# A change to a kernel

A Trainium2 kernel in Tile. Each change is traced through the code before it is run; then its result is given, and at the end why.

## The inputs

From the reference program:

~~~python
D_MODEL = 1024
BATCH = 1
SEQ = 256
DEPTH = 2
CHUNK = 64
Q_BLOCK = 128
D_MIX = D_MODEL
LRU_WIDTH = D_MIX // 2
LRU_BLOCKS = 8
LRU_BLOCK_W = LRU_WIDTH // LRU_BLOCKS
CONV_W = 4
RG_C = 8.0
ATTN_WIDTH = D_MIX - LRU_WIDTH
DIFF_HEADS = 4
DIFF_VDIM = ATTN_WIDTH // DIFF_HEADS
DIFF_DH = DIFF_VDIM // 2
ROPE_THETA = 10000.0
D_IN = 2 * LRU_WIDTH + 3 * ATTN_WIDTH
D_FF = 3 * D_MODEL
N_EXPERTS = 8
TOP_K = 2
N_DENSE = (DEPTH + 1) // 2
N_MOE = DEPTH // 2
EPS = 1e-6
MAX_OFFSET_CHUNKS = 64
kernel_name = 'hybrid_rglru_diffattn_moe_adaln'
~~~

The reference program's inputs, by name, type and shape:

~~~text
x: float32 [1, 256, 1024]
c: float32 [1, 1024]
positions: int32 [1, 256]
ada_w: float32 [2, 1024, 6144]
ada_b: float32 [2, 6144]
ln1_g: float32 [2, 1024]
ln2_g: float32 [2, 1024]
w_in: float32 [2, 1024, 2560]
conv_w: float32 [2, 4, 512]
conv_b: float32 [2, 512]
gate_a_w: float32 [2, 8, 64, 64]
gate_a_b: float32 [2, 512]
gate_x_w: float32 [2, 8, 64, 64]
gate_x_b: float32 [2, 512]
lru_lambda: float32 [2, 512]
lam_q1: float32 [2, 64]
lam_k1: float32 [2, 64]
lam_q2: float32 [2, 64]
lam_k2: float32 [2, 64]
subln_g: float32 [2, 128]
w_out: float32 [2, 1024, 1024]
ffn_w_gate: float32 [1, 1024, 3072]
ffn_w_up: float32 [1, 1024, 3072]
ffn_w_down: float32 [1, 3072, 1024]
moe_router: float32 [1, 1024, 8]
moe_w_gate: float32 [1, 8, 1024, 3072]
moe_w_up: float32 [1, 8, 1024, 3072]
moe_w_down: float32 [1, 8, 3072, 1024]
final_g: float32 [1024]
~~~

## The kernel

This version passes the check below. Parts that the changes do not touch are left out, as marked.

~~~python
import math
from contextlib import ExitStack
import numpy as np
import concourse.bass as bass
import concourse.tile as tile
from concourse import mybir
F32 = mybir.dt.float32
F32R = mybir.dt.float32r
I32 = mybir.dt.int32
U32 = mybir.dt.uint32
AF = mybir.ActivationFunctionType
ALU = mybir.AluOpType
AX = mybir.AxisListType
PSUM = bass.MemoryType.PSUM
P = 128
D = 1024
S = 256
NT = S // P
NK = D // P
L = 2
H = 4
NE = 8
DFF = 3072
NU = DFF // 512
EPS = 1e-6
SCALE = 64 ** -0.5
LINIT = [0.8 - 0.6 * math.exp(-0.3 * l) for l in range(L)]
RAW_BUFS = 10
RAW = 2048
PIECE = 1024
SPLIT_BUFS = 4
AHEAD = 3
# ... lines 33 to 38 stand in the diff
WARM = {"start": [0, 1, 3], "ffn": [1, 4, 7], "mix": [3, 3, 1], "logits": [0, 0], "rank": [3, 2]}
GATE2 = 11
ORDER = 'cst x a posc a inv par w a a w a a pos w a lam a w'
QPOS = 0
ONE = 4
START0 = [0, 2, 0, 2, 0, 2, 0, 0, 0]
ADA1 = [5, 1, 2]
SHORT = 48
# ... lines 47 to 54 stand in the diff
        self.ctx, self.tc, self.nc, self.a = ctx, tc, tc.nc, a
        ctx.enter_context(tc.manual_schedule())
        self.const = ctx.enter_context(tc.tile_pool(name="const", bufs=1))
        self.core = ctx.enter_context(tc.tile_pool(name="core", bufs=1))
        self.rawp = ctx.enter_context(tc.tile_pool(name="rawp", bufs=RAW_BUFS))
        self.whp = ctx.enter_context(tc.tile_pool(name="whp", bufs=SPLIT_BUFS))
# ... lines 61 to 66 stand in the diff
        self.limit = self.first = 1 << 30
# ... lines 68 to 74 stand in the diff
        return t
    def fetch(self):
        i, e = next((i, e) for i, e in enumerate(self.stream) if e[1] is None)
        i -= self.first
# ... lines 79 to 90 stand in the diff
        self.spos += 1
        if self.stream[c][1] is None:
            self.fetch()
        raw = self.stream[c][1][h // PIECE]
        wh = self.whp.tile([P, PIECE], F32R, tag="wh", name="wh")
        wl = self.wlp.tile([P, PIECE], F32R, tag="wl", name="wl")
        nc.scalar.activation(wh, raw, AF.Copy)
        self.rests.append(lambda: nc.vector.tensor_tensor(wl, raw, wh.bitcast(F32), op=ALU.subtract))
        self.ready.append((wh, wl))
        if whole:
            self.split_rest()
    def split_rest(self):
        if self.rests:
            self.rests.pop(0)()
    def quarter(self, n):
        self.tick()
        self.refill()
        return self.piece(n)
# ... lines 109 to 115 stand in the diff
            ps = self.psum.tile([P, P], F32, tag="warm", name="warm")
        for _ in range(n):
            self.nc.tensor.matmul(ps, lhsT=self.ones, rhs=self.ones, start=True, stop=True)
    def after(self, n, fn):
        self.later.append([n, fn])
    def tick(self):
        for e in self.later:
            e[0] -= 1
        due = [e for e in self.later if e[0] <= 0]
        self.later = [e for e in self.later if e[0] > 0]
        for e in due:
            e[1]()
    def flush(self):
        while self.later:
            self.tick()
    def mm3(self, out, xh, xl, wh, wl, start, stop, w_stationary=False):
        mm = self.nc.tensor.matmul
        if w_stationary:
            mm(out, lhsT=wh, rhs=xh, start=start, stop=False)
            mm(out, lhsT=wh, rhs=xl, start=False, stop=False)
            mm(out, lhsT=wl, rhs=xh, start=False, stop=stop)
        else:
            mm(out, lhsT=xh, rhs=wh, start=start, stop=False)
            mm(out, lhsT=xh, rhs=wl, start=False, stop=False)
            mm(out, lhsT=xl, rhs=wh, start=False, stop=stop)
    def setup(self):
        nc, a, const = self.nc, self.a, self.const
        cst = const.tile([P, C_N], F32, name="cst")
# ... lines 144 to 147 left out
        work = self.work
# ... lines 149 to 157 left out
        posc = posc.bitcast(I32)
        dma = nc.sync.dma_start
        dma(ccol, a["ccol"])
        self.ones = const.tile([P, P], F32, name="ones")
        nc.gpsimd.memset(self.ones, 1.0)
        self.csil = const.tile([P, NK], F32, name="csil")
        nc.scalar.activation(self.csil, ccol, AF.Silu)
        first = [a["ada"][0, 0, q, h] for q in range(4) for h in range(2)]
        self.ahead = []
        for what in ORDER.split():
            if what == "a":
                self.ahead.append(self.load(first[len(self.ahead)]))
            elif what == "w":
                self.fetch()
            else:
                dma({"x": self.x, "cst": cst, "par": par, "pos": pos, "lam": lam, "posc": posc, "inv": inv}[what], a[what])
        self.rows = [self.mod_row(0, 0), None, None]
        self.ident = cst[:, C_ID:C_ID + P]
# ... lines 176 to 181 stand in the diff
        for t in range(NT):
            nc.vector.tensor_scalar(ang[:, t * 32:t * 32 + 32], inv, posf[:, t:t + 1], None, op0=ALU.mult)
        magic = 12582912.0
        self.sincos = self.pre.tile([P, 2, NT * 32], F32, name="sincos")
        for i in range(2):
            nc.vector.tensor_scalar(turn, ang, 1.0 / (2 * math.pi), 0.25 * i, op0=ALU.mult, op1=ALU.add)
            nc.vector.tensor_scalar(turn, turn, magic, None, op0=ALU.add)
            nc.vector.tensor_scalar(turn, turn, magic, None, op0=ALU.subtract)
            c1 = 6.28125
            c2 = float(np.float32(round((2 * math.pi - c1) * 2 ** 20) / 2 ** 20))
            c3 = 2 * math.pi - c1 - c2
            nc.vector.scalar_tensor_tensor(red, turn, -c1, ang, op0=ALU.mult, op1=ALU.add)
            nc.vector.scalar_tensor_tensor(red, turn, -c2, red, op0=ALU.mult, op1=ALU.add)
            nc.vector.scalar_tensor_tensor(red, turn, -c3, red, op0=ALU.mult, op1=ALU.add)
            if i:
                nc.vector.tensor_scalar(red, red, math.pi / 2, None, op0=ALU.add)
# ... lines 198 to 210 left out
        nc.vector.tensor_reduce(dots, pr, axis=AX.X, op=ALU.add)
# ... lines 212 to 216 left out
        nc.scalar.activation(u, ab, AF.Exp, scale=-1.0)
# ... lines 218 to 250 left out
        ps = self.psum.tile([P, 512], F32, tag="ada", name="adaps")
# ... lines 252 to 257 left out
        nc.vector.tensor_tensor(row, ps, row, op=ALU.add)
# ... lines 259 to 261 left out
        ps = self.psum.tile([P, 256], F32, tag=bank, name="adaps")
# ... lines 263 to 272 left out
    def ada_sums(self, l, g, half, acc):
        nc = self.nc
        for i in range(NK if half is None else 4):
            raw = self.load(self.a["ada"][l, g, i // 2 + (0 if half is None else 2 * half), i % 2])
            for j in range(2):
                src = raw[:, j * 1024:(j + 1) * 1024]
# ... lines 279 to 281 left out
    def ada_bias(self, l, g, half, n, tag):
        acc = self.work.tile([P, 4 * n], F32, tag=tag, name="sums")
        self.nc.gpsimd.memset(acc, 0.0)
        cols = slice(0, n) if half is None else slice(half * n, half * n + n)
# ... lines 286 to 289 left out
        ps = self.psum.tile([P, n], F32, tag=bank, name="adaps")
# ... lines 291 to 312 left out
        cp = self.psum.tile([P, 4], F32, tag="tr", name="colps")
# ... lines 314 to 322 left out
        cp = self.psum.tile([P, 2, 4], F32, tag="tr", name="colps")
# ... lines 324 to 333 left out
    def mod_cols(self, row, w, name):
        nc = self.nc
        cp = self.psum.tile([P, 4, 4], F32, tag="tr", name="colps")
        for q in range(4):
            nc.tensor.matmul(cp[:, q, :], lhsT=row[:, q * P:(q + 1) * P], rhs=self.sel, start=True, stop=True)
        cols = self.small.tile([P, 2, 4], F32, tag=name, name=name, bufs=1)
# ... lines 340 to 343 left out
        cp = self.psum.tile([P, 2, 4], F32, tag="tr", name="colps")
        for q in range(2):
            nc.tensor.matmul(cp[:, q, :], lhsT=self.rows[2][:, q * P:(q + 1) * P], rhs=self.sel, start=True, stop=True)
        g = self.small.tile([P, 4, 2], F32, tag="gain2", name="gain2", bufs=1)
        lng = self.par[:, l, Q_LN2:Q_LN2 + NK].rearrange("p (j q) -> p j q", j=4)
        nc.vector.scalar_tensor_tensor(g, cp.rearrange("p q j -> p j q"), 1.0, lng, op0=ALU.add, op1=ALU.mult)
        self.gain2 = g.rearrange("p j q -> p (j q)")
    def second_gate(self, banks="row"):
        nc = self.nc
        self.g2 = self.const.tile([P, D], F32, tag="g2", name="g2")
# ... lines 354 to 371 left out
        nc.vector.tensor_scalar(k, v.bitcast(I32), 1, None, op0=ALU.arith_shift_right)
# ... lines 373 to 375 left out
        for _ in range(3):
# ... lines 377 to 381 left out
    def sumsq(self, t, n):
        if n == 0:
            self.ss[t] = self.small.tile([P, 2], F32, tag=f"ss{t}", name="ss")
        junk = self.work.tile([P, 512], F32, tag=self.junk, name="junk", bufs=2)
        self.nc.scalar.activation(junk, self.x[:, t, n * 512:(n + 1) * 512], AF.Square,
                                  accum_out=self.ss[t][:, n:n + 1])
# ... lines 388 to 416 left out
        return self.core.tile([P, D], F32, tag="xn", name=name, bufs=2)
    def flip(self, banks, xn, t, b0):
        for n, ps in enumerate(banks):
            for i in range(2):
                b = b0 + 2 * n + i
                self.nc.tensor.transpose(ps[:, i, t * P:(t + 1) * P], xn[:, b * P:(b + 1) * P], self.ident)
# ... lines 423 to 426 left out
    def modulate(self, hh, hl, b, ps, gain, shift, one=False):
# ... lines 428 to 435 left out
    def cut(self, hi, lo, src, act=False):
        nc = self.nc
        if act:
            nc.scalar.activation(hi, src, AF.Copy)
        else:
            nc.vector.tensor_copy(hi, src)
        nc.vector.tensor_tensor(lo, src, hi.bitcast(F32), op=ALU.subtract)
# ... lines 443 to 457 left out
        wh, wl = self.quarter(2)
        mm = self.nc.tensor.matmul
        tiles = [slice(t * P, (t + 1) * P) for t in range(NT)]
# ... lines 461 to 485 left out
    def rows_by_token(self, ps, xh, xl, first, done, ahead=2):
# ... lines 487 to 509 left out
        tp = self.psum.tile([P, H, P], F32, tag="tr", name="qkT")
# ... lines 511 to 530 left out
    def lru_gates(self, l, which):
# ... lines 532 to 536 left out
        for g in range(2):
# ... lines 538 to 542 left out
            for m in range(2):
                i = 2 * g + m
                nc.scalar.activation(gt[:, i, :], ps[:, m, :], AF.Sigmoid,
                                     bias=self.par[:, l, qb + i:qb + i + 1])
# ... lines 547 to 563 left out
        nc.scalar.activation(self.th, self.th, AF.Sqrt, scale=-1.0)
# ... lines 565 to 570 left out
        for ps in yps:
# ... lines 572 to 579 left out
    def softmax(self, l, qr, kr, hp, t):
        nc = self.nc
        s = self.work.tile([P, 2, 2, S], F32, tag="sm", name="sm", bufs=3)
        ps = [self.psum.tile([P, 2, S], F32, tag="s", name="sps") for _ in range(2)]
        for g in range(2):
            for c in range(2):
                rows = slice(64 * c, 64 * c + 64)
# ... lines 587 to 592 left out
        nc.vector.tensor_reduce(mx, s, axis=AX.X, op=ALU.max, negate=True)
# ... lines 594 to 610 left out
        tp = self.psum.tile([P, 2, NT, P], F32, tag="tr", name="pT")
# ... lines 612 to 633 left out
    def heads_T(self, l, t, o, hi, lo):
        nc = self.nc
        ts = slice(t * P, (t + 1) * P)
        tp = self.psum.tile([P, H, P], F32, tag=("tr", "o0")[t], name="oT")
# ... lines 638 to 642 left out
    def add_to_x(self, t, n, ps, grow):
        nc = self.nc
        ns = slice(n * 512, (n + 1) * 512)
        tmp = self.work.tile([P, 512], F32, tag="rt", name="res", bufs=2)
# ... lines 647 to 649 left out
    def glu_T(self, xh, xl):
        nc = self.nc
        hh = self.work.tile([P, 4, S], F32R, tag="fh", name="fh", bufs=2)
        hl = self.work.tile([P, 4, S], F32R, tag="fl", name="fl", bufs=2)
        sg = [self.work.tile([P, 2, S], F32, tag="sg", name="sg", bufs=2) for _ in range(2)]
# ... lines 655 to 670 left out
    def glu_unit(self, u, nt, xh, xl):
        nc = self.nc
        hh = self.work.tile([P, 4, nt * P], F32R, tag="fh", name="fh", bufs=2)
        hl = self.work.tile([P, 4, nt * P], F32R, tag="fl", name="fl", bufs=2)
        sg = [self.work.tile([P, 512], F32, tag="sg", name="sg", bufs=2) for t in range(nt)]
        gate = [self.psum.tile([P, 512], F32, tag="gu", name="gps") for _ in range(nt)]
        self.columns(gate, xh, xl)
        def act():
            for t in range(nt):
                nc.scalar.activation(sg[t], gate[t], AF.Silu)
        self.after(SILU, act)
        up = [self.psum.tile([P, 512], F32, tag="gu", name="ups") for _ in range(nt)]
        self.columns(up, xh, xl)
        def mul():
            for t in range(nt):
                nc.vector.tensor_tensor(sg[t], sg[t], up[t], op=ALU.mult)
        def flip(t):
            tp = self.psum.tile([P, 4, P], F32, tag="tr", name="hT")
            for b in range(4):
                nc.tensor.transpose(tp[:, b, :], sg[t][:, b * P:(b + 1) * P], self.ident)
            self.after(1, lambda: self.cut(hh[:, :, t * P:(t + 1) * P], hl[:, :, t * P:(t + 1) * P], tp, act=True))
        self.after(MUL0 if u == 0 else MUL, mul)
        for t in range(nt):
            self.after((FLIP0 if u == 0 else FLIP) + t, lambda t=t: flip(t))
# ... lines 695 to 700 stand in the diff
            if i < NU:
                order += [g[i], u[i]]
            if i > 0:
                order.append(d[i - 1])
        for ap in order:
            self.want(ap)
    def mix_start(self, l, xn, setup=None):
        nc = self.nc
        if l == 0:
            for t in range(NT):
                for n in range(2):
                    self.sumsq(t, n)
            for t, y in enumerate(self.inv_rms(*range(NT))):
                xn.append(self.normed(t, y))
        run = lambda steps, n=9: [next(steps, None) for _ in range(n)]
        hh, hl = self.halves("hh"), self.halves("hl")
        zk, zq = [[self.psum.tile([P, 512], F32, tag="z", name="zps") for _ in range(NT)] for _ in range(2)]
        z = self.z = [zq, zk]
        if l == 0:
            steps = self.ada_quarters(self.rows[0])
        banks = {}
        def flip(half, t):
            if t == 0:
                banks[half] = self.flip_banks(2, "hm")
            self.flip(banks[half], xn[t], t, 4 * half)
# ... lines 726 to 780 left out
    def layer_mix(self, l, xn, setup=None):
        nc, after, T = self.nc, self.after, TICKS[l]
# ... lines 783 to 795 left out
        def soft(t, hp):
            steps = self.softmax(l, got["q"], got["k"], hp, t)
# ... lines 798 to 825 left out
        if l == 0:
            first = self.ada(l, 1, self.rows[1])
# ... lines 828 to 850 left out
        ps = [[self.psum.tile([P, 512], F32, tag="wo", name="wops") for _ in range(2)] for _ in range(NT)]
# ... lines 852 to 862 left out
        self.shift2 = self.mod_cols(self.rows[1], 1, "shift2")
# ... lines 864 to 879 left out
    def mix_end(self, l, out):
        gate = self.ada_half(l, 2, 1, self.rows[2], "ada")
# ... lines 882 to 887 left out
    def dense(self, l, out):
        nc = self.nc
        banks, y, gate = self.mix_end(l, out)
        for _ in range(2):
# ... lines 892 to 907 left out
        ps = [[self.psum.tile([P, 512], F32, tag="acc", name="dps") for _ in range(2)] for _ in range(NT)]
        hT = None
# ... lines 910 to 916 left out
        for u in range(NU):
            new = self.glu_T(hh, hl)
            if hT is not None:
                self.down_unit(u - 1, ps, hT)
            hT = new
        self.flush()
        self.rows = [self.pre.tile([P, 512], F32, tag=f"row{g}", name=f"row{g}") for g in range(2)]
# ... lines 924 to 933 left out
    def route(self, out):
        nc, small = self.nc, self.small
        xh = [self.core.tile([P, D], F32R, tag=f"hh{t}", name="xh") for t in range(NT)]
        xl = [self.core.tile([P, D], F32R, tag=f"hl{t}", name="xl") for t in range(NT)]
# ... lines 938 to 969 left out
        for _ in range(HI):
            self.split_next(False)
        best(0)
        nc.vector.tensor_tensor(xl[0], out[0], xh[0].bitcast(F32), op=ALU.subtract)
        best(1)
        self.warm(WARM["rank"][0])
        gate = self.const.tile([P, NT, NE], F32, tag="gates", name="gates")
        mem = self.const.tile([P, NT, NE], F32, tag="member", name="member")
# ... lines 978 to 983 left out
        def gates():
            nc.scalar.activation(e, e, AF.Exp)
            sm = small.tile([P, NT, 1], F32, tag="tops", name="tops")
            nc.vector.tensor_tensor(sm, e[:, :, 0:1], e[:, :, 1:2], op=ALU.add)
            nc.vector.reciprocal(sm, sm)
            nc.vector.tensor_tensor(e, e, sm.to_broadcast([P, NT, 2]), op=ALU.mult)
            nc.vector.tensor_tensor(m, m, e[:, :, :, None].to_broadcast([P, NT, 2, NE]), op=ALU.mult)
            nc.vector.tensor_tensor(gate, m[:, :, 0, :], m[:, :, 1, :], op=ALU.add)
        self.after(4, gates)
        nc.vector.tensor_tensor(xl[1], out[1], xh[1].bitcast(F32), op=ALU.subtract)
        e = small.tile([P, NT, 2], F32, tag="tope", name="tope")
        nc.vector.tensor_tensor(e, top[:, :, 0:2], top[:, :, 0:1].to_broadcast([P, NT, 2]), op=ALU.subtract)
        rk = self.psum.tile([P, NT, NE], F32, tag="rk", name="rk")
        nc.tensor.matmul(rk[:, 0, :], lhsT=self.tri, rhs=mem[:, 0, :], start=True, stop=True)
        nc.tensor.matmul(rk[:, 1, :], lhsT=self.ones, rhs=mem[:, 0, :], start=True, stop=False)
        nc.tensor.matmul(rk[:, 1, :], lhsT=self.tri, rhs=mem[:, 1, :], start=False, stop=True)
        self.warm(WARM["rank"][1])
        self.after(1, lambda: gate2(1))
# ... lines 1002 to 1063 stand in the diff
        parts = []
        for n in range(2):
            ns = slice(n * 512, (n + 1) * 512)
            if last and n == 1:
                yf = work.tile([P, 512], F32, tag="sg", name="yf", bufs=2)
            else:
                yf = self.core.tile([P, 512], F32, tag="row2", name="yf")
            nc.vector.tensor_tensor(yf, y[n], self.g2[:, ns], op=ALU.mult)
            yield
            if last and n == 1:
                parts.append([yf])
                continue
            yy = self.core.tile([P, 2, 512], F32R, tag="xn", name="yy", bufs=2)
            yh, yl = yy[:, 0, :], yy[:, 1, :]
            nc.scalar.activation(yh, yf, AF.Copy)
            yield
            nc.vector.tensor_tensor(yl, yf, yh.bitcast(F32), op=ALU.subtract)
            parts.append((yh, yl))
            yield
        for n in range(2):
            ns = slice(n * 512, (n + 1) * 512)
            for t in range(NT):
                ps = self.psum.tile([P, 512], F32, tag="sc4" if last else "sc", name="scps")
                for i, part in enumerate(parts[n]):
                    p = pt[:, t, :]
                    nc.tensor.matmul(ps, lhsT=p if len(parts[n]) == 2 else p.bitcast(F32), rhs=part, start=(i == 0),
                                     stop=(i == len(parts[n]) - 1))
                yield
                nc.vector.scalar_tensor_tensor(self.x[:, t, ns], ps, gate[:, t, e:e + 1], self.x[:, t, ns],
                                               op0=ALU.mult, op1=ALU.add)
                if last:
                    self.sumsq(t, n)
    def spread(self, ticks, steps):
        ticks = list(ticks)
        def fn():
            n = 0
            while n == 0:
                try:
                    next(steps)
                except StopIteration:
                    return
                n = ticks.pop(0) if len(ticks) > 1 else ticks[0]
            self.after(n, fn)
        self.after(ticks.pop(0), fn)
    def experts(self, out):
# ... lines 1109 to 1170 stand in the diff
            ps = self.psum.tile([P, 4, P], F32, tag="sc", name="gaps2")
            for i in range(4):
                bs = slice((b + i) * P, (b + i + 1) * P)
                for n, (src, t) in enumerate(((xh, 0), (xl, 0), (xh, 1), (xl, 1))):
                    nc.tensor.matmul(ps[:, i, :], lhsT=src[t][:, bs], rhs=pl[:, t, :], start=(n == 0),
                                     stop=(n == 3))
            for i in range(4):
                nc.scalar.activation(ef[:, b + i, :], ps[:, i, :], AF.Identity,
                                     scale=self.gain2[:, b + i:b + i + 1], bias=self.shift2[:, b + i:b + i + 1])
        y = [self.psum.tile([P, 512], F32, tag="ye", name="yps2") for _ in range(2)]
        for u in range(NU):
            pss = []
            for w in ("mg", "mu"):
                raw = [self.load(a[w][e, u, h]).rearrange("p (k c) -> p k c", k=4) for h in range(2)]
                ps = self.psum.tile([P, 512], F32, tag="gu", name="gups2")
                for k in range(NK):
                    nc.tensor.matmul(ps, lhsT=ef[:, k, :], rhs=raw[k // 4][:, k % 4, :], start=(k == 0), stop=(k == NK - 1))
                pss.append(ps)
            s = work.tile([P, 512], F32, tag="sg", name="sg2", bufs=2)
            nc.scalar.activation(s, pss[0], AF.Silu)
            nc.vector.tensor_tensor(s, s, pss[1], op=ALU.mult)
            tp = self.psum.tile([P, 4, P], F32, tag="tr", name="hT2")
            for b in range(4):
                nc.tensor.transpose(tp[:, b, :], s[:, b * P:(b + 1) * P], self.ident)
            hT = work.tile([P, 4, P], F32, tag="fh", name="fh2", bufs=2)
            nc.scalar.activation(hT, tp, AF.Copy)
            raw = [self.load(a["md"][e, u, h]).rearrange("p (b n) -> p b n", b=4) for h in range(2)]
            for n in range(2):
                for b in range(4):
                    nc.tensor.matmul(y[n], lhsT=hT[:, b, :], rhs=raw[n][:, b, :],
                                     start=(u == 0 and b == 0), stop=(u == NU - 1 and b == 3))
        for _ in self.scatter(e, y, pt, gate):
            pass
    def final_gain(self):
        nc = self.nc
        self.fg = self.work.tile([P, D], F32, tag="eh", name="fg", bufs=3)
        row = self.core.tile([P, 512], F32, tag="row2", name="frow")
# ... lines 1208 to 1210 left out
    def final(self):
        nc = self.nc
        o = [[self.work.tile([P, 512], F32, tag=("fh", "fl")[n], name="o", bufs=2) for n in range(2)] for _ in range(NT)]
        for t, n in ((0, 0), (1, 0), (0, 1)):
            ns = slice(n * 512, (n + 1) * 512)
            nc.gpsimd.tensor_tensor(o[t][n], self.x[:, t, ns], self.fg[:, ns], op=ALU.mult)
        for t in range(NT):
            r, = self.inv_rms(t)
            for n in range(2):
                ns = slice(n * 512, (n + 1) * 512)
                if (t, n) == (1, 1):
                    nc.vector.scalar_tensor_tensor(o[t][n], self.x[:, t, ns], r, self.fg[:, ns], op0=ALU.mult,
                                                   op1=ALU.mult)
                else:
                    nc.scalar.activation(o[t][n], o[t][n], AF.Copy, scale=r)
                nc.sync.dma_start(self.a["out"][:, t, ns], o[t][n])
    def build(self):
        a, tc = self.a, self.tc
        for l in range(L):
            for c in range(5):
                self.want(a["win"][l, c])
            for c in (0, 1):
                self.want(a["wout"][l, c])
            if l == 0:
# ... lines 1235 to 1242 stand in the diff
                                   v=[3, 4], o0=[1], o1=[2], wo=[5, 3, 6, 4], row=[1, 2], row1=[2, 1], h=[3, 1, 5, 2],
                                   lps=[6, 4], rk=[6], gT=[6, 7, 5, 0], acc=[3, 4, 1, 2], sums=[5], gu=[0, 5, 6], ye=[1, 2],
                                   sc=[3, 4], sc4=[3, 4, 0, 5]))
        self.ss = {}
        with pool(name="pre", bufs=1) as self.pre:
            for l in range(L):
                with pool(name="mix", bufs=1) as self.work:
                    setup = None
                    if l == 0:
                        xn = []
                        setup = self.setup()
                        next(setup)
                    if l == 0:
                        self.rows[1] = self.mod_row(l, 1)
# ... lines 1257 to 1264 left out
        self.tiles = tiles
# ... lines 1266 to 1272 left out
        self.pool, self.uses, self.at = pool, uses, {u: 0 for u in uses}
# ... lines 1274 to 1276 left out
    def tile(self, shape, dtype, tag, name):
        banks = self.uses[tag]
        b = banks[self.at[tag] % len(banks)]
        self.at[tag] += 1
        n = int(np.prod(shape[1:]))
        t = self.pool.tile([P, 512], dtype, tag=f"bank{b}", name=name, bufs=1)[:, :n]
        if len(shape) == 3:
            t = t.rearrange("p (a b) -> p a b", a=shape[1])
        if len(shape) == 4:
            t = t.rearrange("p (a b c) -> p a b c", a=shape[1], b=shape[2])
        return t
def layout(i):
# ... lines 1289 to 1305 left out
    cols = [1024 + np.arange(1024), np.arange(512), 512 + np.arange(512), 2048 + np.arange(512)]
# ... lines 1307 to 1315 left out
    rows = lambda w: f(np.moveaxis(w.reshape(w.shape[:-2] + (w.shape[-2] // 512, 4, P, 2, 512)), (-3, -2), (-4, -3))).reshape(
# ... lines 1317 to 1345 left out
    gw = np.zeros((L, P, 8, P), np.float32)
    for w, n in enumerate(("gate_a_w", "gate_x_w")):
        g = f(i[n])
        for t in range(4):
            for s in range(2):
                gw[:, s * 64:(s + 1) * 64, w * 4 + t, s * 64:(s + 1) * 64] = g[:, 2 * t + s]
    r["gw"] = gw
    cst = np.zeros((P, C_N), np.float32)
    cst[:, C_ID:C_ID + P] = np.eye(P)
    cst[:, C_TRI:C_TRI + P] = np.triu(np.ones((P, P)), 1)
# ... lines 1356 to 1361 stand in the diff
def kernel(**inputs):
    import concourse.bacc as bacc
    from concourse.bass_utils import run_bass_kernel_spmd
    arrays = layout(inputs)
    nc = bacc.Bacc("TRN2", target_bir_lowering=False, num_devices=1)
    aps = {n: nc.dram_tensor("i_" + n, v.shape, mybir.dt.from_np(v.dtype), kind="ExternalInput").ap()
           for n, v in arrays.items()}
    aps["out"] = nc.dram_tensor("o_out", (P, NT, D), F32, kind="ExternalOutput").ap()
    with tile.TileContext(nc) as tc, ExitStack() as ctx:
        Kernel(ctx, tc, aps).build()
    r = run_bass_kernel_spmd(nc, [{"i_" + n: v for n, v in arrays.items()}], core_ids=[0])
    o = np.asarray(r.results[0]["o_out"])
    return np.ascontiguousarray(o.transpose(1, 0, 2)).reshape(1, S, D)
~~~

## The check

Each version is built for the chip and then run in the instruction-level simulator with its race detector on. The run must end, and the outputs must be finite and agree with the reference within bounds. A version can fail by a data race, a semaphore race, a deadlock, NaN or inf, wrong values, a read of memory that it has not written, or a refusal by the build. The simulator fills memory that was never written with NaN and refuses most reads of bytes that still belong to an earlier tile. Tile gives a tile its slot at its first write; tiles of one tag take their slots in the order in which the code first writes them, while other ready work may be reordered; a deadlock over slots is found when the kernel is built.

## Change 1, to the kernel above

~~~diff
--- before.py
+++ after.py
@@ -33,6 +33,11 @@
 FIRST = [1, 9, 8]
 GATHER = [18, 7, 10]
 SCATTER = [1, 1, 1, 6, 1, 1, 5, 2, 2, 2, 2]
+SCATTER_S = [1, 1, 1, 2, 2, 2, 2]
+PLACES = [0, 5, 1, 2, 6, 3, 4, 7]
+LONG = 5
+BIG = [p < LONG for p in PLACES]
+HALF = P // 2
 HI = 4
 MORE = [0, 0, 0]
 START1 = [1, 0, 1]
@@ -47,8 +52,8 @@
 FLIP, FLIP0, SILU, MUL, MUL0 = 3, 5, 3, 1, 2
 BOTH = 0
 TICKS = [{"setup": [3, 4, 5, 5, 6, 11], "steps": [1, 1, 1, 4], "rk": [9, 10], "rq": [10, 10], "tk": [10, 11], "tq": [12, 12], "s": [12, 14, 16, 17], "conv": [13, 13], "gate": [14, 14], "decay": 15, "scan": 16, "gelu": 17, "out": [19, 19], "v": 22, "att": [22, 22], "norm": [22, 27], "ada": [12, 12, 12, 15, 15, 16, 19, 19, 20], "fill": [0, 4, 4]}, {"setup": [1, 3, 3, 7, 7, 8, 10], "steps": [1, 1, 1, 4], "rk": [9, 9], "rq": [10, 11], "tk": [10, 10], "tq": [11, 12], "s": [12, 14, 16, 17], "conv": [11, 13], "gate": [14, 14], "decay": 15, "scan": 16, "gelu": 17, "out": [19, 21], "v": 21, "att": [22, 24], "norm": [23, 31], "ada": [7, 9, 10, 10, 15, 15, 16, 17, 18], "fill": [1, 1, 3]}]
-C_ID, C_TRI, C_IOTA, C_SEL = 0, 128, 256, 384
-C_N = 388
+C_ID, C_TRI, C_IOTA, C_SEL, C_TIE, C_PLACE = 0, 128, 256, 384, 388, 396
+C_N = 404
 Q_LN1, Q_LN2, Q_CW, Q_CB, Q_BA, Q_BX, Q_LAM, Q_SUB, Q_N = 0, 8, 16, 32, 36, 40, 44, 48, 49
 class Kernel:
     def __init__(self, ctx, tc, a):
@@ -61,6 +66,7 @@
         self.wlp = ctx.enter_context(tc.tile_pool(name="wlp", bufs=SPLIT_BUFS))
         self.small = ctx.enter_context(tc.tile_pool(name="small", bufs=2))
         self.stream = []
+        self.whole = set()
         self.spos = 0
         self.ready = []
         self.rests = []
@@ -68,7 +74,9 @@
         self.later = []
         self.dbg = {}
     def want(self, ap):
-        self.stream += [[ap[h], None] for h in range(2)]
+        self.stream += [[(lambda h=h: ap[h]), None] for h in range(2)]
+    def split_at(self, i):
+        return i < len(self.stream) and i not in self.whole
     def load(self, ap, pool=None, tag="raw", bufs=RAW_BUFS):
         t = (pool or self.rawp).tile([P, RAW], F32, tag=tag, name="raw", bufs=bufs)
         self.nc.sync.dma_start(t, ap)
@@ -79,12 +87,24 @@
         n = RAW_BUFS + (2 if 0 <= i < SHORT else 1)
         more = (i if i < SHORT else i - SHORT) % n - RAW_BUFS if i >= 0 else -1
         if more < 1:
-            t = self.load(e[0], *((self.moe, "raw2", 1) if more == 0 else ()))
+            t = self.load(e[0](), *((self.moe, "raw2", 1) if more == 0 else ()))
             e[1] = [t[:, h:h + PIECE] for h in range(0, RAW, PIECE)]
         else:
             e[1] = [self.moe.tile([P, PIECE], F32, tag=tag, name="raw", bufs=3) for tag in ("eh", "el")]
+            ap = e[0]()
             for h, t in enumerate(e[1]):
-                self.nc.sync.dma_start(t, e[0][:, h * PIECE:(h + 1) * PIECE])
+                self.nc.sync.dma_start(t, ap[:, h * PIECE:(h + 1) * PIECE])
+    def raws(self, n):
+        assert not self.ready and self.spos * PIECE % RAW == 0
+        out = []
+        for _ in range(n):
+            c = self.spos * PIECE // RAW
+            assert c in self.whole
+            self.spos += RAW // PIECE
+            if self.stream[c][1] is None:
+                self.fetch()
+            out.append([w.rearrange("p (a b) -> p a b", a=2) for w in self.stream[c][1]])
+        return out
     def split_next(self, whole=True):
         nc = self.nc
         c, h = divmod(self.spos * PIECE, RAW)
@@ -109,7 +129,7 @@
     def piece(self, n):
         return [w.rearrange("p (a b) -> p a b", a=n) for w in self.ready.pop(0)]
     def refill(self, most=1 + AHEAD):
-        while len(self.ready) < most and self.spos < self.limit and self.spos * PIECE < RAW * len(self.stream):
+        while len(self.ready) < most and self.spos < self.limit and self.split_at(self.spos * PIECE // RAW):
             self.split_next()
     def warm(self, n):
         if n:
@@ -176,6 +196,8 @@
         self.tri = cst[:, C_TRI:C_TRI + P]
         self.iota = cst[:, C_IOTA:C_IOTA + P]
         self.sel = cst[:, C_SEL:C_SEL + 4]
+        self.tie = cst[:, C_TIE:C_TIE + NE]
+        self.places = cst[:, C_PLACE:C_PLACE + NE]
         self.par = par
         yield
         nc.vector.tensor_copy(posf, posc)
@@ -695,6 +717,66 @@
         return hh, hl
     def down_unit(self, u, ps, hT):
         self.rows_of(ps, hT[0], hT[1], u == 0, u == NU - 1)
+    def glu_half(self, eh):
+        nc = self.nc
+        hT = self.work.tile([P, 4, P], F32, tag="fh", name="hTs", bufs=2)
+        sg = self.work.tile([P, 512], F32, tag="sg", name="sgs", bufs=2)
+        pss = []
+        for name in ("gps", "ups"):
+            ps = self.psum.tile([P, 512], F32, tag="gu", name=name)
+            pss.append(ps)
+            for h in range(2):
+                w = self.raws(2)
+                for i in range(4):
+                    k = 4 * h + i
+                    self.tick()
+                    for c in range(2):
+                        nc.tensor.matmul(ps[c * HALF:(c + 1) * HALF, :], lhsT=eh[:, k, :],
+                                         rhs=w[c][i // 2][:, i % 2, :], start=k == 0, stop=k == NK - 1)
+            if name == "gps":
+                self.after(1, lambda: nc.scalar.activation(sg, pss[0], AF.Silu))
+        def flip():
+            tp = self.psum.tile([P, 4, P], F32, tag="tr", name="hTp")
+            for b in range(4):
+                nc.tensor.transpose(tp[:, b, :], sg[:, b * P:(b + 1) * P], self.ident)
+            self.after(1, lambda: nc.scalar.activation(hT, tp, AF.Copy))
+        self.after(1, lambda: nc.vector.tensor_tensor(sg, sg, pss[1], op=ALU.mult))
+        self.after(3, flip)
+        return hT
+    def down_half(self, i, y, hT):
+        for c in range(2):
+            w = self.raws(2)
+            for b in range(4):
+                self.tick()
+                for n in range(2):
+                    self.nc.tensor.matmul(y[n * HALF:(n + 1) * HALF, :], lhsT=hT[:, b, c * HALF:(c + 1) * HALF],
+                                          rhs=w[n][b // 2][:, b % 2, :], start=i == 0 and c == 0 and b == 0,
+                                          stop=i == 2 and c == 1 and b == 3)
+    def want_half(self, g, u, d):
+        first = len(self.stream)
+        entry = lambda ap, i, h: [lambda: ap(i)[h], None]
+        for i in range(4):
+            if i < 3:
+                for ap in (g, u):
+                    self.stream += [entry(ap, 2 * i + c, h) for h in range(2) for c in range(2)]
+            if i > 0:
+                self.stream += [entry(d, 2 * i - 2 + c, n) for c in range(2) for n in range(2)]
+        self.whole |= set(range(first, len(self.stream)))
+    def want_big(self, g, u, d):
+        for i in range(NU + 1):
+            aps = ([(g, i), (u, i)] if i < NU else []) + ([(d, i - 1)] if i > 0 else [])
+            for ap, n in aps:
+                self.stream += [[(lambda ap=ap, n=n, h=h: ap(n)[h]), None] for h in range(2)]
+    def weights_of(self, j, name):
+        if j == 0:
+            return lambda i: self.a[name][0, i]
+        def chunk(i):
+            if j not in self.regs:
+                self.regs[j] = self.nc.values_load(self.eid[0:1, j:j + 1], engines=[mybir.EngineType.SP], min_val=0,
+                                                   max_val=NE - 1,
+                                                   skip_runtime_bounds_check_because="an entry of a permutation of the experts")
+            return self.a[name][bass.ds(self.regs[j], 1), i].rearrange("o h p c -> (o h) p c")
+        return chunk
     def want_glu(self, g, u, d):
         order = []
         for i in range(NU + 1):
@@ -1002,62 +1084,133 @@
         self.after(GATE2, lambda: self.second_gate("sc"))
         rank = self.const.tile([P, NT, NE], F32, tag="rank", name="rank")
         nc.vector.scalar_tensor_tensor(rank, rk, 1.0, mem, op0=ALU.add, op1=ALU.mult)
-        def most():
-            all_ = self.psum.tile([P, NE], F32, tag="tr", name="all")
-            nc.tensor.matmul(all_, lhsT=self.ones, rhs=mem[:, 0, :], start=True, stop=False)
-            nc.tensor.matmul(all_, lhsT=self.ones, rhs=mem[:, 1, :], start=False, stop=True)
-            cnt = small.tile([P, 1], F32, tag="cnt", name="cnt")
-            nc.vector.tensor_reduce(cnt, all_, axis=AX.X, op=ALU.max)
-            self.most = self.const.tile([P, 1], I32, tag="most", name="most")
-            nc.vector.tensor_copy(self.most, cnt)
-        self.after(9, most)
+        self.rank, self.gate = rank, gate
+        self.spread([9, 3], self.sort(mem))
         return rank, gate, xh, xl
+    def sort(self, mem):
+        nc, const = self.nc, self.const
+        f = [self.small.tile([P, NE], F32, tag=f"sort{i}", name=f"sort{i}", bufs=1) for i in range(5)]
+        cnt, key, place, cap, ef = f
+        q = const.tile([P, NE, NE], F32, tag="order", name="order")
+        self.eid = const.tile([P, NE], I32, tag="eid", name="eid")
+        self.most = const.tile([P, 1], I32, tag="most", name="most")
+        self.rankp, self.gatep, self.over = [const.tile([P, NT, NE], F32, tag=n, name=n)
+                                             for n in ("rankp", "gatep", "over")]
+        tmp = self.small.tile([P, NE, NE], F32, tag="sortq", name="sortq", bufs=1)
+        ks = lambda w: w[:, None, :].to_broadcast([P, NE, NE])
+        js = lambda w: w[:, :, None].to_broadcast([P, NE, NE])
+        all_ = self.psum.tile([P, NE], F32, tag="tr", name="all")
+        nc.tensor.matmul(all_, lhsT=self.ones, rhs=mem[:, 0, :], start=True, stop=False)
+        nc.tensor.matmul(all_, lhsT=self.ones, rhs=mem[:, 1, :], start=False, stop=True)
+        nc.vector.tensor_copy(cnt, all_)
+        nc.vector.scalar_tensor_tensor(key, cnt, float(NE), self.tie, op0=ALU.mult, op1=ALU.add)
+        nc.vector.tensor_tensor(tmp, ks(key), js(key), op=ALU.is_gt)
+        nc.vector.tensor_reduce(place, tmp, axis=AX.X, op=ALU.add)
+        nc.vector.tensor_tensor(q, js(self.places), ks(place), op=ALU.is_equal)
+        nc.vector.tensor_tensor(tmp, q, ks(self.iota[:, 0:NE]), op=ALU.mult)
+        nc.vector.tensor_reduce(ef, tmp, axis=AX.X, op=ALU.add)
+        nc.vector.tensor_copy(self.eid, ef)
+        yield
+        for src, out in ((self.rank, self.rankp), (self.gate, self.gatep)):
+            for t in range(NT):
+                tmp = self.small.tile([P, NE, NE], F32, tag="sortq", name="sortq", bufs=1)
+                nc.vector.tensor_tensor(tmp, q, ks(src[:, t, :]), op=ALU.mult)
+                nc.vector.tensor_reduce(out[:, t, :], tmp, axis=AX.X, op=ALU.add)
+            yield
+        nc.vector.tensor_scalar(cap, place, LONG - 0.5, float(HALF), op0=ALU.is_lt, op1=ALU.mult)
+        nc.vector.tensor_scalar(cap, cap, float(HALF), None, op0=ALU.add)
+        nc.vector.tensor_tensor(self.over, self.rank, cap[:, None, :].to_broadcast([P, NT, NE]), op=ALU.subtract)
+        nc.vector.tensor_tensor(cnt, cnt, cap, op=ALU.subtract)
+        nc.vector.tensor_reduce(key[:, 0:1], cnt, axis=AX.X, op=ALU.max)
+        nc.vector.tensor_scalar(key[:, 0:1], key[:, 0:1], 0.0, None, op0=ALU.max)
+        nc.vector.tensor_copy(self.most, key[:, 0:1])
     def place(self, rank, e, base, out, dt_cols):
         for t in range(NT):
             self.nc.vector.tensor_scalar(out[:, t, dt_cols], self.iota, float(base + 1), rank[:, t, e:e + 1],
                                          op0=ALU.add, op1=ALU.is_equal)
-    def gather_pair(self, e0, rank, xh, xl, tag="sc"):
+    def place_half(self, rank, e, out):
+        io = self.iota[:, None, 0:HALF].to_broadcast([P, 2, HALF])
+        for t in range(NT):
+            self.nc.vector.tensor_scalar(out[:, t, :].rearrange("p (a b) -> p a b", a=2), io, 1.0, rank[:, t, e:e + 1],
+                                         op0=ALU.add, op1=ALU.is_equal)
+    def slots(self, single):
+        pl = self.work.tile([P, NT, 2 * P], F32R, tag="pl", name="pl", bufs=1)
+        if single:
+            self.nc.gpsimd.memset(pl[:, :, P:].bitcast(F32), 0.0)
+        return pl
+    def gather(self, js, xh, xl, pl=None):
         nc, work = self.nc, self.work
-        pl = work.tile([P, NT, 2 * P], F32R, tag="pl", name="pl", bufs=1)
-        for j in range(2):
-            self.place(rank, e0 + j, 0, pl, slice(j * P, (j + 1) * P))
+        first = pl is not None
+        if not first:
+            pl = self.slots(len(js) == 1)
+        rank = self.rank if first else self.rankp
+        for n, j in enumerate(js):
+            cols = slice(n * P, (n + 1) * P)
+            if BIG[j]:
+                self.place(rank, j, 0, pl, cols)
+            else:
+                self.place_half(rank, j, pl[:, :, cols])
         yield
-        pts = []
-        outs = [[work.tile([P, NK, P], F32R, tag=g, name=g, bufs=3) for g in ("eh", "el")] for _ in range(2)]
-        self.pairs.append((outs, pts))
-        def bring(b, ps, j):
-            ef = work.tile([P, 2, P], F32, tag="ef", name="ef", bufs=2)
-            js = slice(j * P, (j + 1) * P)
+        outs = []
+        for j in js:
+            if BIG[j]:
+                outs.append([work.tile([P, NK, P], F32R, tag=g, name=g, bufs=3) for g in ("eh", "el")])
+            else:
+                outs.append([work.tile([P, NK, HALF], F32, tag="eh", name="ef", bufs=3)])
+        def bring(b, ps, n):
+            if BIG[js[n]]:
+                ef = work.tile([P, 2, P], F32, tag="ef", name="ef", bufs=2)
+                w = P
+            else:
+                ef, w = outs[n][0][:, b:b + 2, :], HALF
             for i in range(2):
-                nc.scalar.activation(ef[:, i, :], ps[:, i, js], AF.Identity, scale=self.gain2[:, b + i:b + i + 1],
-                                     bias=self.shift2[:, b + i:b + i + 1])
-            self.cut(outs[j][0][:, b:b + 2, :], outs[j][1][:, b:b + 2, :], ef, act=j == 1 or BOTH)
-        later = []
+                nc.scalar.activation(ef[:, i, :], ps[:, i, n * P:n * P + w], AF.Identity,
+                                     scale=self.gain2[:, b + i:b + i + 1], bias=self.shift2[:, b + i:b + i + 1])
+            if BIG[js[n]]:
+                self.cut(outs[n][0][:, b:b + 2, :], outs[n][1][:, b:b + 2, :], ef, act=n == 1)
         for b in range(0, NK, 2):
-            ps = self.psum.tile([P, 2, 2 * P], F32, tag=tag, name="gaps")
+            ps = self.psum.tile([P, 2, 2 * P], F32, tag="h" if first else "sc", name="gaps")
             for i in range(2):
                 bs = slice((b + i) * P, (b + i + 1) * P)
                 for n, (src, t) in enumerate(((xh, 0), (xl, 0), (xh, 1), (xl, 1))):
                     nc.tensor.matmul(ps[:, i, :], lhsT=src[t][:, bs], rhs=pl[:, t, :], start=(n == 0),
                                      stop=(n == 3))
-            bring(b, ps, 0)
-            self.split_rest()
-            if tag == "sc":
-                bring(b, ps, 1)
+            for n in range(len(js)):
+                bring(b, ps, n)
+                if n == 0:
+                    self.split_rest()
+            if not first:
                 yield
-            else:
-                later.append((b, ps))
-        for j in range(2):
-            if later:
-                for b, ps in later[2 - 2 * j:4 - 2 * j]:
-                    bring(b, ps, 1)
+        for n, j in enumerate(js):
             tp = self.psum.tile([P, NT, P], F32, tag="tr", name="plT")
             for t in range(NT):
-                nc.tensor.transpose(tp[:, t, :], pl[:, t, j * P:(j + 1) * P].bitcast(F32), self.ident)
-            pt = work.tile([P, NT, P], F32R, tag="pt", name="pt", bufs=4)
+                nc.tensor.transpose(tp[:, t, :], pl[:, t, n * P:(n + 1) * P].bitcast(F32), self.ident)
+            pt = work.tile([P, NT, P], F32R, tag="pt", name="pt", bufs=3)
             nc.scalar.activation(pt, tp, AF.Copy)
-            pts.append(pt)
+            self.taken[j] = outs[n], pt
             self.split_rest()
+            yield
+    def scatter_half(self, j, y, pt, last=False):
+        nc = self.nc
+        yf = self.core.tile([P, 512], F32, tag="row2", name="yf")
+        for n in range(2):
+            rows = slice(n * HALF, (n + 1) * HALF)
+            nc.vector.tensor_tensor(yf[rows], y[rows], self.g2[rows, n * 512:(n + 1) * 512], op=ALU.mult)
+        yield
+        pss = {}
+        for t in range(NT):
+            for n in range(2):
+                rows = slice(n * HALF, (n + 1) * HALF)
+                ps = self.psum.tile([P, 512], F32, tag="sc4" if last else "sc", name="scps")
+                nc.tensor.matmul(ps, lhsT=pt[rows, t, :].bitcast(F32), rhs=yf[rows], start=True, stop=True)
+                pss[n] = ps
+            yield
+            for n in range(2):
+                ns = slice(n * 512, (n + 1) * 512)
+                nc.vector.scalar_tensor_tensor(self.x[:, t, ns], pss[n], self.gatep[:, t, j:j + 1], self.x[:, t, ns],
+                                               op0=ALU.mult, op1=ALU.add)
+                if last:
+                    self.sumsq(t, n)
             yield
     def scatter(self, e, y, pt, gate, last=False):
         nc, work = self.nc, self.work
@@ -1109,62 +1262,71 @@
         nc, a = self.nc, self.a
         self.work = self.moe
         self.junk = "sg"
+        pl = self.slots(True)
         rank, gate, xh, xl = self.route(out)
-        self.pairs = []
-        steps = self.gather_pair(0, rank, xh, xl, "h")
+        self.taken = {}
+        steps = self.gather([0], xh, xl, pl)
         next(steps)
         self.split_rest()
         self.spread(FIRST, steps)
         self.tick()
-        for e in range(NE):
-            outs, pts = self.pairs[e // 2]
-            eh, el = outs[e % 2]
-            if e % 2 == 1 and e + 1 < NE:
-                self.spread(GATHER, self.gather_pair(e + 1, rank, xh, xl))
-            if e + 1 == NE:
+        for j in range(NE):
+            outs, pt = self.taken[j]
+            last = j + 1 == NE
+            if j % 2 == 0 and not last:
+                self.spread(GATHER, self.gather([i for i in (j + 1, j + 2) if i < NE], xh, xl))
+            if last:
                 self.after(30, self.final_gain)
-            y = [self.psum.tile([P, 512], F32, tag="ye", name="yps") for _ in range(2)]
             hT = None
-            for u in range(NU):
-                new = self.glu_unit(u, 1, eh, el)
-                if hT is not None:
-                    self.down_unit(u - 1, [y], hT)
-                hT = new
-            if e + 1 < NE:
+            if BIG[j]:
+                y = [self.psum.tile([P, 512], F32, tag="ye", name="yps") for _ in range(2)]
+                for u in range(NU):
+                    new = self.glu_unit(u, 1, *outs)
+                    if hT is not None:
+                        self.down_unit(u - 1, [y], hT)
+                    hT = new
                 self.down_unit(NU - 1, [y], hT)
-                self.spread(SCATTER, self.scatter(e, y, pts[e % 2], gate))
-        self.flush()
-        steps = self.scatter(NE - 1, y, pts[1], gate, last=True)
-        for i in range(4):
-            wh, wl = self.quarter(2)
-            for j in range(2):
-                b = i % 2 * 2 + j
-                self.mm3(y[i // 2], hT[0][:, b, :], hT[1][:, b, :], wh[:, j, :], wl[:, j, :], False, b == 3)
-            if i == 1:
-                for _ in range(3):
-                    next(steps)
+                steps = self.scatter(j, y, pt, self.gatep)
+                ticks = SCATTER
+            else:
+                y = self.psum.tile([P, 512], F32, tag="ye", name="yps")
+                for i in range(3):
+                    new = self.glu_half(outs[0])
+                    if hT is not None:
+                        self.down_half(i - 1, y, hT)
+                    hT = new
+                if last:
+                    self.flush()
+                self.down_half(2, y, hT)
+                steps = self.scatter_half(j, y, pt, last)
+                ticks = SCATTER_S
+            if not last:
+                self.spread(ticks, steps)
         for _ in steps:
             pass
         self.final()
-        self.overflow(rank, gate, xh, xl)
-    def overflow(self, rank, gate, xh, xl):
+        self.overflow(self.gate, xh, xl)
+    def overflow(self, gate, xh, xl):
         nc, tc, a = self.nc, self.tc, self.a
         n = nc.values_load(self.most[0:1, 0:1])
         with tc.If(n > P):
             for e in range(NE):
-                self.stream_plain(e, rank, gate, xh, xl)
+                self.stream_plain(e, P, gate, xh, xl)
+        with tc.If(n > 0):
+            for e in range(NE):
+                self.stream_plain(e, 0, gate, xh, xl)
             for t in range(NT):
                 for n in range(2):
                     self.sumsq(t, n)
             self.final()
-    def stream_plain(self, e, rank, gate, xh, xl):
+    def stream_plain(self, e, base, gate, xh, xl):
         nc, work, a = self.nc, self.work, self.a
         pl = work.tile([P, NT, 2 * P], F32R, tag="pl", name="pl2", bufs=1)[:, :, 0:P]
-        self.place(rank, e, P, pl, slice(0, P))
+        self.place(self.over, e, base, pl, slice(0, P))
         tp = self.psum.tile([P, NT, P], F32, tag="tr", name="plT2")
         for t in range(NT):
             nc.tensor.transpose(tp[:, t, :], pl[:, t, :].bitcast(F32), self.ident)
-        pt = work.tile([P, NT, P], F32R, tag="pt", name="pt2", bufs=4)
+        pt = work.tile([P, NT, P], F32R, tag="pt", name="pt2", bufs=3)
         nc.scalar.activation(pt, tp, AF.Copy)
         ef = work.tile([P, NK, P], F32, tag="el", name="ef2", bufs=3)
         for b in range(0, NK, 4):
@@ -1235,8 +1397,10 @@
                 self.want_glu(a["fg"], a["fu"], a["fd"])
             else:
                 self.first = len(self.stream)
-                for e in range(NE):
-                    self.want_glu(a["mg"][e], a["mu"][e], a["md"][e])
+                self.regs = {}
+                for j in range(NE):
+                    chunks = [self.weights_of(j, n) for n in ("mg", "mu", "md")]
+                    (self.want_big if BIG[j] else self.want_half)(*chunks)
         pool = tc.tile_pool
         ps = self.ctx.enter_context(pool(name="psum", bufs=1, space=PSUM))
         self.psum = Banks(ps, dict(ada=[0], warm=[7], tr=[7], hm=[3, 4], z=[1, 2, 5, 6], x=[3, 4], y=[1, 2], s=[5, 6], lg=[3, 4],
@@ -1356,6 +1520,9 @@
     cst[:, C_IOTA:C_IOTA + P] = np.arange(P)
     for j in range(4):
         cst[32 * j, C_SEL + j] = 1.0
+    cst[:, C_TIE:C_TIE + NE] = NE - 1 - np.arange(NE)
+    cst[:, C_TIE] += NE * (S + 1)
+    cst[:, C_PLACE:C_PLACE + NE] = PLACES
     r["cst"] = cst
     r["final_g"] = f(i["final_g"]).reshape(2, D // 2)
     return r
~~~

### Trace

1. Hunks in order.
 - Constants: `PLACES`, `LONG = 5`, `BIG`, `HALF = 64`, `SCATTER_S`. `SHORT = 48`, `RAW_BUFS = 10` and `GATHER = [18, 7, 10]` stay.
 - `cst` grows from 388 to 404 columns (tie, places).
 - Stream entries become callables; `whole` marks chunks not to split. `fetch` calls `e[0]()`; `raws` hands out unsplit chunks; `refill` stops at whole chunks.
 - `glu_half`, `down_half`: 64-slot experts in plain F32, tags `fh`, `sg`, banks `gu`, `tr`, `ye`.
 - `want_half`, `want_big`, `weights_of`: order of weights, expert number in an SP register.
 - `sort` replaces `most`: `eid`, `rankp`, `gatep`, `over`, `most`, tag `sortq`.
 - `place_half`, `slots`, `gather`, `scatter_half`: tags `pl`, `eh`, `el`, `ef`, `pt` (4 to 3 bufs), `row2`, banks `h`, `sc`, `sc4`, `tr`.
 - `experts`: gathers start at even j, for j+1 and j+2. `overflow` gets two passes. `build` and `layout` follow.

2. Constants. `BIG` over `[0, 5, 1, 2, 6, 3, 4, 7]` is T F T T F T T F, so j = 1, 4, 7 are small. Expert 0 gets 8·257 = 2056 on its tie, above any other key (at most 256·8 + 6 = 2054), so its place is 0 and `PLACES[0] = 0` agrees with `self.a[name][0, i]`. Keys are distinct, so places are a permutation. Consistent.

3. Stream order for small experts. `want_half` lists for each i: g then u, each as (h, c) pairs, then d of i-1 as (c, n). `glu_half` takes `raws(2)` per h, with `w[c]`; `down_half` takes `raws(2)` per c, with `w[n]`. For i = 0, 1, 2 and the trailing down the two sequences agree: 24 + 12 = 36 chunks. Big experts: 6·4 + 6·2 = 36 as well. No mismatch.

4. `glu_half` matmuls. `lhsT=eh[:, k, :]` is [128, 64], output `ps[c * HALF:(c + 1) * HALF, :]` starts at partition 0 or 64. Two groups open in one bank: does the second `start` clear the first? The Trainium skill's PSUM page says the flag clears only the quadrants written, and 0-63 and 64-127 share none. The same holds for `y[n * HALF:...]` in `down_half`. Legal.

5. `scatter_half` contracts over 64 rows at partition 0 and at 64, two row tiles. Can they meet in one bank? Each takes a fresh `sc` tile from [3, 4] (in the last expert an `sc4` tile from [3, 4, 0, 5]), and every user of `sc` in the main path takes an even count, so n = 0 and n = 1 land in different banks. `place_half` writes the 64 slots twice, so `pt[rows]` holds them for both halves. Closed.

6. Sort before its readers. `spread([9, 3], ...)` runs at ticks 9, 12, 15, 18 from the end of `route`; one `self.tick()` precedes the loop, so loop ticks 8, 11, 14, 17. `rankp` is first read by the gather of loop tick 18. `eid` is first needed by chunk 36. Both are written earlier in code order.

7. First gather. With `first` there is no yield between the four banks, so the step at tick 1 sets `taken[0]` before the loop reads it. `memset` zeroes `pl[:, :, P:]`, so the 256-wide moving operand is written in full.

8. Now slots of tag `eh`, `bufs=3`. Who are the tenants during j = 0? First, `eh` of expert 0, written in step 7 and read as the operand of every unit up to u = 5. Second, weight chunks: `fetch` has, for i < 48, n = 12 and `more = i % 12 - 10`. For i = 11, 23, 35, 47 that is 1, and the chunk goes to `[self.moe.tile([P, PIECE], F32, tag=tag, name="raw", bufs=3) for tag in ("eh", "el")]`. The first half takes an `eh` slot, the second an `el` slot.

9. Third, the new gather. `if j % 2 == 0 and not last` holds at j = 0, so `gather([1, 2])` is spread with 18, 7, 10: placing at tick 18, first `bring` at tick 25. For j = 1 (small), `outs.append([work.tile([P, NK, HALF], F32, tag="eh", name="ef", bufs=3)])` is written directly by the ACTIVATE; for j = 2 (big) the cut writes one `eh` and one `el`. After tick 25 the tag holds expert 0, expert 1 and expert 2: three of three.

10. Where does the stream stand at tick 25? `quarter` ticks once per piece, and a chunk is 2 pieces. At most 25 pieces have been taken, plus 1 + `AHEAD` = 4 split ahead: about 29. Chunk 11 (pieces 22, 23) has been fetched and split, its `eh` half read at once, so its slot can pass to expert 2. Chunk 23 (pieces 46, 47) has not been fetched: `if self.stream[c][1] is None: self.fetch()` issues it only when its split comes, around tick 43. Extra ticks elsewhere would only bring the gather earlier relative to the stream. So in code order chunk 23's `eh` tile is first written after those of experts 1 and 2.

11. Can any of the three slots be freed for chunk 23? Expert 1's tile is read in j = 1, expert 2's in j = 2. Expert 0's is last read by `glu_unit(5, ...)`, whose weights lie in the later part of the 36 chunks. Those chunks are loaded by `nc.sync.dma_start` behind chunk 23 on the same queue, split in order through `wh`/`wl` with 4 bufs each, and multiplied after chunk 23's matmuls. So chunk 23's load waits for the release of an `eh` tile, that release waits for unit 5, and unit 5 waits for chunk 23. This is a cycle.

12. Is the same count a contradiction for the passing version? There the pair (0, 1) held two `eh` slots and the extra chunk the third through e = 0. The next gather started at e = 1; its first write came at tick 72 + 25 = 97. Chunk 47, the last extra under `SHORT = 48`, has pieces 94 and 95 and was split about tick 90, before that write, with expert 0's slot already released. So `SHORT = 48` fitted the old gather. The diff moves the gather one expert earlier and leaves `SHORT` alone; chunks 23, 35 and 47 now fall after it.

13. Tag `el`: expert 0, expert 2 and the extra chunk make three, which fits in j = 0. Only `eh` overflows, because the small expert takes an `eh` slot as well.

14. Other places, briefly. For j = 4 (72 ticks) `taken[5]` is set at tick 65 and `taken[6]` at 75, before use. `tr` flips of `glu_half` fall at ticks 19, 35, 59 there, clear of the gather's transposes at 65 and 75. The `ye` tile of j = 1 is read at the first scatter tick, long before j = 2 writes that bank.

15. Weighing. The slot cycle of steps 8 to 11 does not depend on data or timing: four live tenants want three slots, in a fixed code order. It arises while the kernel is built, before any simulation. The remaining risk of another letter is a refusal of an operand at the call (the F32 `memset` into an F32R tile, or the register-indexed address), on which the Trainium skill does not say anything decisive. The forecast is a deadlock over the `eh` slots.

Verdict before the run: it deadlocks (chance of passing: 6 in 100).

### Result

The version deadlocked.

~~~text
DeadlockException: Deadlock detected!
Tile raw_5654 (needed by I-5656, InstDMACopy from kernel.py::96) is waiting for a slot of tag 'eh' of pool 'moe' (bufs=3); all of that tag's slots are held by ef_5388, eh_4962, eh_5389.
If the tiles on a line above must be live at the same time, raise bufs= for their tag or give some of them another tag.
  line 1537, in kernel: with tile.TileContext(nc) as tc, ExitStack() as ctx:
~~~

## Trying a fix

Step 11 names this cycle: raw_5654, consistent with chunk 23's eh half, waits while all three slots of tag eh hold eh_4962 (expert 0), ef_5388 (expert 1) and eh_5389 (expert 2). SHORT = 48 must end after chunk 11, which also covers chunks 35 and 47.

~~~diff
--- before.py
+++ after.py
@@ -49,5 +49,5 @@
 START0 = [0, 2, 0, 2, 0, 2, 0, 0, 0]
 ADA1 = [5, 1, 2]
-SHORT = 48
+SHORT = 12
 FLIP, FLIP0, SILU, MUL, MUL0 = 3, 5, 3, 1, 2
 BOTH = 0
~~~

With SHORT = 12 only chunk 11 borrows eh and el, and its split near tick 20 precedes the gather's writes at tick 25. Later chunks rotate through ten raw slots and raw2. Later gathers need at most three eh slots: experts 2, 3, 4, then 4, 5, 6. No space is added. The deadlock may have hidden a simulator fault in the register-indexed loads, the half-bank matmuls or the sort, which is the main remaining risk. Chance of passing: 83 in 100.

The patched version passed the check.

The pass confirms that the slot cycle is gone and that the build hid no second fault that this check sees; the patched version was not run on a chip. The patch cures the fault and keeps the whole change. It gives up the `eh`/`el` landing space for chunks 23, 35 and 47, so fewer chunks can be in flight there. By the same tick count only chunk 23 was in the cycle: chunks 35 and 47 are fetched after the matmuls of expert 0's unit 5, so expert 0's slot can be released for them, and they lose the space only because `SHORT` is one threshold. The tick of chunk 11's split rests on the left-out body of `columns`.

## Why change 1 failed

The rule that decides the case is Tile's: a tile takes its slot at its first write, and tiles of one tag are first written in code order, so chunk 23's tile, first written after those of experts 1 and 2, has to wait for one of the three slots, and each of these is released only after work that comes behind chunk 23. The message states the full tag.

Before the change, `SHORT = 48` was safe because the next gather, started at e = 1, first wrote an `eh` tile only after the last chunk that borrows an `eh` slot had been split.

On a chip. The build stops while the instructions are being ordered, so no program exists and nothing reaches a chip.

The trace in hindsight. The verdict was right, and steps 8 to 11 decided it. The old order also recounts: 72 + 25 = 97, after chunk 47's pieces 94 and 95 are split at about tick 90.

Step 5 rested partly on left-out lines, since the body of `second_gate`, called as `second_gate("sc")`, is not printed in full. Its even count is not needed, because `scatter_half` takes two consecutive tiles of `sc` (in the last expert, of `sc4`) with no yield between them. Step 10's one tick per piece rests for big experts on the left-out body of `columns`.

The pass of the patched version settles the open doubts of step 15 on the F32 `memset` and the register address, as far as the build and simulator go.

To carry over. When a change moves the first write of a tile, as a gather moved earlier does, or gives a tag another tenant, recount every tenant of that tag from that point on, including weight chunks that `fetch` places in the same tag under a threshold such as `SHORT` that fitted the old order.
